# A change to a kernel

A Trainium2 kernel in raw Bass for eight cores. Each change is traced through the code before it is run; then its result is given, and at the end why.

## The inputs

From the reference program:

~~~python
D_MODEL = 1024
BATCH = 1
SEQ = 1024
DEPTH = 1
CHUNK = 64
NORM_EPS = 1e-6
NEG_INF = -1e30
SWA_HEADS = 8
SWA_KV_HEADS = 2
SWA_HEAD_DIM = 64
SWA_WINDOW = 128
SWA_WINDOW_CHUNKS = SWA_WINDOW // CHUNK
DIFF_HEADS = 4
DIFF_HEAD_DIM = 64
DIFF_Q_BLOCK = 128
A_Q = SWA_HEADS * SWA_HEAD_DIM
A_KV = SWA_KV_HEADS * SWA_HEAD_DIM
B_QK = DIFF_HEADS * 2 * DIFF_HEAD_DIM
B_V = DIFF_HEADS * 2 * DIFF_HEAD_DIM
N_BRANCHES = 2
GATE_W = N_BRANCHES * D_MODEL
SPLIT_WIDTHS = (A_Q, A_KV, A_KV, B_QK, B_QK, B_V, GATE_W)
IN_WIDTH = sum(SPLIT_WIDTHS)
PEER_HEADS = 8
PEER_N_KEYS = 128
PEER_EXPERTS = PEER_N_KEYS * PEER_N_KEYS
PEER_QUERY_DIM = 256
PEER_HALF = PEER_QUERY_DIM // 2
PEER_TOPK = 16
PEER_TOKEN_BLOCK = 128
kernel_name = "hybrid_swa_sink_diffattn_peer_block"
_drawn_inputs = setup_inputs
def setup_inputs(seed: int = 0) -> dict:
    key = jax.random.key(seed)
    ks = jax.random.split(key, 18)
    D = D_MODEL
    nrm = lambda k, shape, s: jax.random.normal(k, shape, jnp.float32) * s
    return {
        "x": nrm(ks[0], (BATCH, SEQ, D), 1.0),
        "norm_mix_g": 1.0 + nrm(ks[1], (DEPTH, D), 0.02),
        "w_in": nrm(ks[2], (DEPTH, D, IN_WIDTH), D ** -0.5),
        "gate_bias": nrm(ks[3], (DEPTH, GATE_W), 0.1),
        "sinks": nrm(ks[4], (DEPTH, SWA_HEADS), 0.5),
        "diff_lambda": nrm(ks[5], (DEPTH, 4, DIFF_HEAD_DIM), 0.1),
        "diff_subln_g": 1.0 + nrm(ks[6], (DEPTH, 2 * DIFF_HEAD_DIM), 0.02),
        "w_up_a": nrm(ks[7], (DEPTH, A_Q, D), A_Q ** -0.5),
        "w_up_b": nrm(ks[8], (DEPTH, B_V, D), B_V ** -0.5),
        "w_out": nrm(ks[9], (DEPTH, D, D), D ** -0.5),
        "norm_ffn_g": 1.0 + nrm(ks[10], (DEPTH, D), 0.02),
        "peer_wq": nrm(ks[11], (DEPTH, D, PEER_HEADS * PEER_QUERY_DIM), D ** -0.5),
        "peer_subkeys": nrm(ks[12], (DEPTH, PEER_HEADS, 2, PEER_N_KEYS, PEER_HALF), PEER_HALF ** -0.5),
        "peer_u": nrm(ks[13], (DEPTH, PEER_EXPERTS, D), D ** -0.5),
        "peer_v": nrm(ks[14], (DEPTH, PEER_EXPERTS, D), PEER_HEADS ** -0.5),
        "norm_final_g": 1.0 + nrm(ks[15], (D,), 0.02),
    }
def setup_inputs(seed=0):
    import zlib
    import numpy as np
    out = dict(_drawn_inputs(seed))
    spreads = {}
    factors = {'sinks': 6.239, 'diff_subln_g': 3.192, 'norm_final_g': 8.196, 'norm_ffn_g': 3.649}
    for name, (base, spread) in spreads.items():
        noise = np.random.default_rng([zlib.crc32(name.encode()), seed]).standard_normal(out[name].shape)
        drawn = base * np.exp(spread * noise) if base else spread * noise
        out[name] = __import__('jax').numpy.asarray(drawn.astype(out[name].dtype))
    for name, factor in factors.items():
        out[name] = (out[name] * factor).astype(out[name].dtype)
    return out
~~~

## The kernel

This version passes the check below. Parts that the changes do not touch are left out, as marked.

~~~python
import numpy as np
import concourse.bass as bass
from concourse import mybir
from concourse.alu_op_type import AluOpType as ALU
F32 = mybir.dt.float32
F32R = mybir.dt.float32r
U32 = mybir.dt.uint32
ACT = mybir.ActivationFunctionType
AX = mybir.AxisListType
CORES = 8
P = 128
D = 1024
T = 1024
KT = D // P
SLOTS = T // P
WC = 256
CHUNK, HD = 64, 64
EPS = 1e-6
LAMBDA_INIT = 0.2
SWA_HEADS, DIFF_HEADS = 8, 4
QA, KA, VA, QB, KB, VB, GL = 0, 512, 640, 768, 1280, 1792, 2304
PH, NK, TOPK = 8, 128, 16
EXPERTS = NK * NK
PICKS = PH * TOPK
SHORT = TOPK // 2
CANDS = TOPK + (TOPK - 1) * SHORT
LOWEST = -3.0e38
CHUNKS = ([("V", 0), ("Q", 0), ("Q", 1), ("Q", 2), ("Q", 3), ("SW", 0), ("V", 1), ("K", 0), ("K", 1)]
          + [("G", c) for c in range(8)] + [("U", c) for c in range(4)] + [("O", c) for c in range(4)]
          + [("W", h) for h in range(PH)])
NUMBER = {c: n for n, c in enumerate(CHUNKS)}
LATE = NUMBER["G", 0]
SPLIT = [n for n, (kind, _) in enumerate(CHUNKS) if kind not in "UW"]
SPLIT_KB = [64, 80, 96, 8]
RAW_KB = [128, 136, 144, 24, 32, 40, 48, 112, 120, 80]
EARLY_RAW = 3
LATE_RAW = [0, 1, 2, 3, 0, 1, 4, 5, 6, 2, 3, 0, 1, 4, 5, 6, 7, 8, 2, 3, 0, 1, 4, 9]
KEYS = [(0, 0), (0, 1), (1, 0), (1, 1), (2, 0), (3, 0), (2, 1), (3, 1)]
NEAR_USED = KEYS.index((3, 0)) + 1
def split_slot(n):
    if n < LATE:
        return n % 3 if n < NUMBER["K", 0] else 1 - (n - NUMBER["K", 0])
    return (1, 3, 0)[(SPLIT.index(n) - LATE) % 3]
def before_split(n):
    before = [m for m in SPLIT if m < n and split_slot(m) == split_slot(n)]
    return before[-1] if before else None
def raw_slot(n):
    if n < LATE:
        return n % EARLY_RAW
    return LATE_RAW[n - LATE]
def raw_loads(n):
    return 16 * sum(raw_slot(m) == raw_slot(n) for m in range(n + 1))
Q_BANKS = (4, 5, 0, 6)
RSTD_GROUPS = [slice(0, 2), slice(2, SLOTS)]
FOURS = PICKS // 4 - 3
_sizes = [4] * FOURS + [2, 2] + [1] * (PICKS - 4 * FOURS - 4)
GROUPS = [(sum(_sizes[:i]), sum(_sizes[:i + 1])) for i in range(len(_sizes))]
GROUP_OF = [i for i, (a, b) in enumerate(GROUPS) for _ in range(a, b)]
ROW_KB = [56, 112, 152, 160, 168, 64, 72, 88, 8, 16, 120, 24, 32, 40]
ROWS, NEW_ROWS = len(ROW_KB), 11
DIAGS = 4
FRONT = [("gain", 0), ("low", 0), ("split_first", 0), ("gain", 1), ("split_first", 1), ("low", 1), ("gain", 2)]
_between = {
    4: [("square", 0)],
    5: [("split", 1), ("split", 2), ("square", 1), ("rstd", 0), ("value_out", 0)]}
for _s in range(SLOTS):
    FRONT += [("value", 0, _s)]
    if _s + 3 < SLOTS:
        FRONT += [("gain", _s + 3)]
    if _s + 2 < SLOTS:
        FRONT += [("low", _s + 2)]
    FRONT += _between.get(_s, [])
_O = NUMBER["O", 0]
FRONT += [
# ... lines 75 to 105 left out
BACK = []
# ... lines 107 to 121 left out
def used_wait(eng, sems, n):
    kind, c = CHUNKS[n]
    sem, value = {"V": ("v_sum", 4 * c + 4), "Q": ("q_sum", c + 1), "SW": ("swa_kv_sum", 1), "K": ("k_sum", 4 * c + 4),
                  "G": ("gate_sum", c + 1), "U": ("up_sum", c + 1), "O": ("out_sum", c + 1),
                  "W": ("q2_sum", c + 1)}[kind]
    eng.wait_ge(sems[sem], value)
def f32(ap):
    return ap.bitcast(F32)
def rep(ap, axis, n):
    ap = ap.unsqueeze(axis)
    return ap.broadcast_to([n if a == axis else c for a, c in enumerate(ap.shape)])
def three_pass(nc, out, ah, al, bh, bl, first, last):
    nc.tensor.matmul(out, ah, bh, start=first, stop=False)
    nc.tensor.matmul(out, ah, bl, start=False, stop=False)
    return nc.tensor.matmul(out, al, bh, start=False, stop=last)
def build_program(nc):
    def dram(name, shape, kind="ExternalInput"):
        return nc.dram_tensor(name, shape, F32, kind=kind).ap()
# ... lines 140 to 144 left out
    experts = dram("experts", (EXPERTS, 2 * D))
# ... lines 146 to 154 left out
    out_d = dram("out", (P, D), "ExternalOutput")
    def at(name, kb, shape, dtype=F32):
        return nc.alloc_sbuf_tensor_at(name, shape, dtype, offset=16512 + int(kb * 1024))
    bank = nc.alloc_psum_tensor("banks", [P, 8, 512], F32)
# ... lines 159 to 187 left out
    bias = at("gate_bias_sb", 180, [P, 2 * D])
# ... lines 189 to 198 left out
    gain_final = at("gain_final", 203, [P, D])
    rows = [at(f"expert_rows{s}", kb, [P, 2 * D]) for s, kb in enumerate(ROW_KB)]
    y = at("y", 100, [P, D])
    q2T = [at(f"q2T{u}", 192 + u, [P, 2, P]) for u in range(2)]
# ... lines 203 to 208 left out
    expert, gate_w, hidden, act, act_w = (
        at(n, kb, [P, PICKS], U32 if n == "expert" else F32)
        for n, kb in (("expert", 199), ("gate_w", 199.5), ("hidden", 200), ("act", 200.5), ("act_w", 201)))
    top = at("top", 201.5, [P, 2, TOPK])
    top_i = at("top_index", 201.625, [P, 2, TOPK], U32)
    top_f = at("top_index_f", 201.75, [P, 2, TOPK])
    best = at("best", 201.875, [P, TOPK])
    best_i = at("best_index", 201.9375, [P, TOPK], U32)
    place = at("place", 202, [P, TOPK])
    rank_i = at("rank_i", 202.0625, [P, TOPK], U32)
    rank = at("rank", 202.125, [P, 2, TOPK])
    begin = at("row_begin", 202.25, [P, TOPK])
    found = at("found", 202.3125, [P, 2, TOPK])
    best_e = at("best_exp", 202.4375, [P, TOPK])
    best_n = at("best_norm", 202.5, [P, 2])
    expert_f = at("expert_f", 202.5625, [P, TOPK])
    last_f = at("last_rows_f", 202.625, [P, 2])
    last_uv = at("last_rows", 202.65625, [P, 2], U32)
    ss, sd, rs = (at(n, 207.5 + kb, [P, 16]) for n, kb in (("sumsq_sb", 0), ("std_sb", 0.0625), ("rstd_sb", 0.125)))
    eps = at("eps", 207.6875, [P, 1])
    iota = at("iota16_sb", 207.75, [P, TOPK])
    lam = at("lambda_small", 207.8125, [P, 8])
    g_sub = at("subln_gain", 198, [P, P])
    mx, ng, sm, rc, es, sink = (at(n, 198.5 + m / 32, [P, SWA_HEADS]) for m, n in
                                enumerate(("max", "negmax", "sum", "recip", "sink_term", "sink")))
    mx_d, ng_d, sm_d, rc_d = (at(n, 198.6875 + m / 32, [P, DIFF_HEADS, 2]) for m, n in
                              enumerate(("max_d", "negmax_d", "sum_d", "recip_d")))
    ratio = at("ratio", 198.8125, [P, DIFF_HEADS])
    lam_in = at("lambda_parts", 196, [P, 4, HD])
    lam_prod = at("lambda_products", 197, [P, 2, HD])
    rs_diag = at("rstd_diag", 203, [P, SLOTS, P])
    ones = at("ones", 175, [P, P])
    g_mix = at("mix_gain", 207.71875, [P, KT])
    S = {}
    def sem(*names):
        for n in names:
            S[n] = nc.alloc_semaphore(n)
    x_in = [nc.alloc_semaphore(f"x_in{s}") for s in range(SLOTS)]
    w_in = [nc.alloc_semaphore(f"w_in{s}") for s in range(len(RAW_KB))]
    xT_in = [nc.alloc_semaphore(f"x_turned_in{s}") for s in range(SLOTS)]
    row_in = [nc.alloc_semaphore(f"row_in{s}") for s in range(ROWS)]
    sem("ident_in", "gain_in", "first_in", "small_in", "swa_tab_in", "gate_bias_in", "subkeys_in", "x_own_in", "gain_ffn_in", "diff_tab_in",
        "gain_final_in", "last_v_in", "stored", "eps_set",
        "sumsq", "std", "rs_diag_made", "rstd_k_out", "x_hi", "first_hi", "w_hi", "v_out", "q_out", "qT_out", "swa_kv_out", "kT_swa_out", "lam_exp", "swa_exped",
        "swa_t_out",
        "k_hi", "q_hi", "exped", "t_out", "head_std", "sig_done", "oT_out", "mT_hi", "x1_squared", "std2", "x_ps", "x2T_out",
        "q2T_out", "keys_out",
        "best_exped", "gelued", "diag_made", "std3",
        "dve", "rstd", "ones_set", "k_scaled", "k_out", "q_lo", "x_gained", "x_lo", "first_lo", "w_lo", "lam_sum", "swa_masked", "o_swa", "masked", "weighed", "o_out",
        "head_squared", "o_ready", "gate_added", "merged", "mT_lo", "x1_added", "x1_summed", "x1_gained", "rstd2", "best_in", "picked",
        "dotted", "act_weighed", "acc_summed", "normed",
        "spread", "v_sum", "q_sum", "q_turned", "swa_kv_sum", "k_turned", "swa_scored", "swa_turned", "swa_valued", "k_sum", "scored",
        "turned", "valued", "gate_sum", "o_turned", "up_sum", "m_turned", "out_sum", "x2_turned", "q2_sum",
        "key_scored", "half_added", "added")
    x_ps = bank[:, 0:2, :].rearrange("p b c -> p (b c)")
    with nc.Block() as block:
        @block.sync
        def _(eng):
            def load(n):
                before = [m for m in range(n) if raw_slot(m) == raw_slot(n)]
                if before and before[-1] in SPLIT:
                    eng.wait_ge(S["w_lo"], SPLIT.index(before[-1]) + 1)
                elif before:
                    used_wait(eng, S, before[-1])
                eng.dma_start(raw[raw_slot(n)][:, :, :], weights[n]).then_inc(w_in[raw_slot(n)], 16)
            def load_x(s):
                eng.dma_start(x_raw[s][:, :], x_rows[s]).then_inc(x_in[s], 16)
            def load_xT(s):
                eng.dma_start(xg[s][:, :, :], x_turned[s]).then_inc(xT_in[s], 16)
            load_xT(0)
            eng.dma_start(g_mix[:, :], mix_gain).then_inc(S["gain_in"], 16)
            half = KT // 2
            eng.dma_start(raw[0][:, :half, :], weights[0][:, :half, :]).then_inc(S["first_in"], 16)
            load_xT(1)
            eng.dma_start(raw[0][:, half:, :], weights[0][:, half:, :]).then_inc(w_in[0], 16)
            for s in range(2, SLOTS):
                load_xT(s)
            load(1)
# ... lines 287 to 294 left out
            eng.dma_start(g_sub[:, :], subln_g.partition_broadcast(P)).then_inc(S["small_in"], 16)
            eng.wait_ge(S["x_lo"], SLOTS)
            load_x(2)
            load(4)
# ... lines 299 to 302 left out
            for s in range(5, SLOTS):
                if s == SLOTS - 1:
                    eng.wait_ge(S["sumsq"], 1)
                load_x(s)
            eng.dma_start(swa_tab[:, :, :], swa_bias).then_inc(S["swa_tab_in"], 16)
            eng.dma_start(diff_tab[:, :], diff_bias[0]).then_inc(S["diff_tab_in"], 16)
            load(7)
            eng.wait_ge(S["swa_masked"], 1)
            eng.dma_start(bias[:, :], gate_bias.partition_broadcast(P)).then_inc(S["gate_bias_in"], 16)
            for n in range(8, LATE + EARLY_RAW):
                load(n)
            eng.wait_ge(S["spread"], 1)
            eng.dma_start(gain_final[:, :], gains["norm_final_g"].partition_broadcast(P)).then_inc(S["gain_final_in"], 16)
            def load_table(h):
                eng.wait_ge(S["masked"], h)
                eng.dma_start(diff_tab[:, :], diff_bias[h]).then_inc(S["diff_tab_in"], 16)
# ... lines 319 to 332 left out
            eng.dma_start(x_own[:, :], x_rows[0]).then_inc(S["x_own_in"], 16)
            for n in range(NUMBER["U", 2], NUMBER["O", 3]):
                load(n)
            eng.wait_ge(S["valued"], DIFF_HEADS)
            for n in (NUMBER["W", 0], NUMBER["W", 1], NUMBER["O", 3], NUMBER["W", 2], NUMBER["W", 3]):
                load(n)
            used_wait(eng, S, NUMBER["G", 7])
            eng.dma_start(skT[:, :, :], subkeys).then_inc(S["subkeys_in"], 16)
            for n in range(NUMBER["W", 4], NUMBER["W", PH - 1]):
                load(n)
            used_wait(eng, S, NUMBER["O", 1])
            load(NUMBER["W", PH - 1])
            for b in range(2):
                half = slice(b * 512, (b + 1) * 512)
                eng.wait_ge(S["normed"], b + 1)
                eng.dma_start(out_d[:, half], y[:, half]).then_inc(S["stored"], 16)
            eng.wait_ge(S["stored"], 32)
        @block.gpsimd
        def _(eng):
            for j in range(PICKS):
                if j < 2:
                    eng.wait_ge(S["picked"], j + 1)
                elif j == SHORT or j % TOPK == 0:
                    eng.wait_ge(S["picked"], j // TOPK + 3)
                if ROW_KB[j % ROWS] == RAW_KB[raw_slot(NUMBER["W", 1])] and j < ROWS:
                    used_wait(eng, S, NUMBER["W", 1])
                if j == NEW_ROWS:
                    used_wait(eng, S, len(CHUNKS) - 1)
                if j >= ROWS:
                    eng.wait_ge(S["added"], j - ROWS + 1)
                if j == PICKS - 1:
                    eng.wait_ge(S["picked"], PH + 3)
                if j < PICKS - 1:
                    eng.indirect_dma_start(rows[j % ROWS][:, :], None, experts,
                                           bass.IndirectOffsetOnAxis(expert[:, j:j + 1], 0)).then_inc(row_in[j % ROWS], 16)
                else:
                    for i, came in enumerate((row_in[j % ROWS], S["last_v_in"])):
                        eng.indirect_dma_start(rows[j % ROWS][:, i * D:(i + 1) * D], None,
                                               experts.rearrange("e (i d) -> (e i) d", i=2),
                                               bass.IndirectOffsetOnAxis(last_uv[:, i:i + 1], 0)).then_inc(came, 16)
        @block.tensor
        def _(eng):
            def two(t, s, k):
                return t[:, s, 0, k, :], t[:, s, 1, k, :]
            def turn(pairs):
                for dst, src in pairs:
                    last = nc.tensor.transpose(dst, src, ident)
                return last
            def project(chunk, to, left, k0=0, k1=KT, start=True, stop=True):
                n = NUMBER[chunk]
                eng.wait_ge(w_in[raw_slot(n)], raw_loads(n))
                for k in range(k0, k1):
                    last = nc.tensor.matmul(to, left[:, k, :], raw[raw_slot(n)][:, k, :], start=start and k == k0,
                                            stop=stop and k == k1 - 1)
                return last
            def out(c, k0, k1):
                n = NUMBER["O", c]
                u = split_slot(n)
                eng.wait_ge(S["w_lo"], SPLIT.index(n) + 1)
                eng.wait_ge(S["mT_lo"], k1 // 2)
                for k in range(k0, k1):
                    last = three_pass(nc, bank[:, c % 2, 0:WC], mT[:, 0, k, :], mT[:, 1, k, :], wh[u][:, k, :],
                                      wl[u][:, k, :], k == 0, k == KT - 1)
                return last
            def query2(h, i, to, k0, k1):
                n = NUMBER["W", h]
                eng.wait_ge(w_in[raw_slot(n)], raw_loads(n))
                for k in range(k0, k1):
                    last = nc.tensor.matmul(to, raw[raw_slot(n)][:, k, i * P:(i + 1) * P], x2T[:, k, :], start=k == 0,
                                            stop=k == KT - 1)
                return last
            for step, *a in FRONT + BACK:
# ... lines 405 to 617 left out
                    else:
                        eng.wait_ge(S["subkeys_in"], 16)
                    for i in range(2):
                        last = nc.tensor.matmul(bank[:, 7, i * P:(i + 1) * P], q2T[h % 2][:, i, :],
                                                skT[:, 2 * h + i, :], start=True, stop=True)
                    last.then_inc(S["key_scored"], 1)
                elif step == "dots_x":
                    for b in range(2):
                        nc.tensor.matmul(bank[:, 2 + b, :], ident, x1[:, b * 512:(b + 1) * 512], start=True, stop=False)
                elif step == "add":
                    j = a[0]
                    eng.wait_ge(S["diag_made"], j + 1)
                    if j == PICKS - 1:
                        eng.wait_ge(S["last_v_in"], 16)
                    for b in range(2):
                        last = nc.tensor.matmul(bank[:, 2 + b, :], diag[j % DIAGS][:, :],
                                                rows[j % ROWS][:, D + b * 512:D + (b + 1) * 512],
                                                start=False, stop=j == PICKS - 1)
                        if j == PICKS - 1 and b == 0:
                            last.then_inc(S["half_added"], 1)
                    last.then_inc(S["added"], 1)
        @block.scalar
        def _(eng):
            def copy(dst, src, name, scale=1.0):
                nc.scalar.activation(dst, src, ACT.Copy, scale=scale).then_inc(S[name], 1)
            eng.wait_ge(S["eps_set"], 1)
            nc.scalar.activation(sd[:, 15:16], eps[:, :], ACT.Sqrt)
            for step, *a in FRONT + BACK:
                if step == "gain":
                    s = a[0]
                    eng.wait_ge(S["x_gained"], s + 1)
                    copy(xT[:, s, 0, :, :], xg[s][:, :, :], "x_hi")
                elif step == "split_first" and a[0] == 0:
                    eng.wait_ge(S["first_in"], 16)
                    copy(wh[0][:, :KT // 2, :], raw[0][:, :KT // 2, :], "first_hi")
                    eng.wait_ge(w_in[0], 16)
                    copy(wh[0][:, KT // 2:, :], raw[0][:, KT // 2:, :], "w_hi")
                elif step == "square":
                    s = a[0]
                    eng.wait_ge(x_in[s], 16)
                    if s:
                        eng.wait_ge(S["sumsq"], s)
                    nc.scalar.activation(squares[:, :], x_raw[s][:, :], ACT.Square,
                                         accum_out=ss[:, s:s + 1]).then_inc(S["sumsq"], 1)
                elif step == "rstd":
                    group = RSTD_GROUPS[a[0]]
                    eng.wait_ge(S["sumsq"], group.stop)
                    nc.scalar.activation(sd[:, group], ss[:, group], ACT.Sqrt, bias=eps[:, :],
                                         scale=1.0 / D).then_inc(S["std"], 1)
                elif step in ("split", "split_high"):
                    n = a[0]
# ... lines 669 to 673 left out
                    elif n == 2:
                        eng.wait_ge(S["x_lo"], SLOTS)
                    copy(wh[split_slot(n)][:, :, :], raw[raw_slot(n)][:, :, :], "w_hi")
                elif step == "value_out":
# ... lines 678 to 735 left out
                elif step == "key_out":
                    h, half = a
                    t = slice(half * 512, (half + 1) * 512)
                    eng.wait_ge(S["k_scaled"], KEYS.index((h, half)) + 1)
                    copy(kh[h % 2][:, t], ks[h % 2][:, t], "k_hi")
                elif step == "turn_w":
# ... lines 742 to 748 left out
                elif step == "head_norm":
                    eng.wait_ge(S["head_squared"], DIFF_HEADS)
                    nc.scalar.activation(sd[:, 8:12], ss[:, 8:12], ACT.Sqrt, bias=eps[:, :],
                                         scale=1.0 / (2 * HD)).then_inc(S["head_std"], 1)
                elif step == "turn_o":
                    b = a[0]
# ... lines 755 to 765 left out
                elif step == "residual":
# ... lines 767 to 769 left out
                    nc.scalar.activation(squares2[:, w], x1[:, w], ACT.Square,
                                         accum_out=ss[:, 12 + c:13 + c]).then_inc(S["x1_squared"], 1)
                elif step == "norm2" and a[0] == 0:
                    eng.wait_ge(S["x1_summed"], 1)
                    nc.scalar.activation(sd[:, 12:13], ss[:, 8:9], ACT.Sqrt, bias=eps[:, :],
                                         scale=1.0 / D).then_inc(S["std2"], 1)
                elif step == "turn_x2":
                    c = a[0]
# ... lines 778 to 792 left out
                elif step == "shares":
                    h = a[0]
                    eng.wait_ge(S["best_in"], h + 1)
                    eng.wait_ge(S["rstd2"], 1)
                    nc.scalar.activation(best_e[:, :], best_e[:, :], ACT.Exp, scale=rs[:, 12:13],
                                         accum_out=best_n[:, 0:1]).then_inc(S["best_exped"], 1)
                elif step == "gelu":
                    g = slice(*GROUPS[a[0]])
                    eng.wait_ge(S["dotted"], GROUPS[a[0]][1])
                    nc.scalar.activation(act[:, g], hidden[:, g], ACT.Gelu, scale=rs[:, 12:13]).then_inc(S["gelued"], 1)
                elif step == "add":
                    j = a[0]
                    eng.wait_ge(S["act_weighed"], GROUP_OF[j] + 1)
                    if j >= DIAGS:
                        eng.wait_ge(S["added"], j - DIAGS + 1)
                    nc.scalar.activation(diag[j % DIAGS][:, :], ident, ACT.Copy,
                                         scale=act_w[:, j:j + 1]).then_inc(S["diag_made"], 1)
            nc.scalar.activation(sd[:, 14:15], eps[:, :], ACT.Sqrt)
            for b in range(2):
                if b:
                    eng.wait_ge(S["added"], PICKS)
                else:
                    eng.wait_ge(S["half_added"], 1)
                nc.scalar.activation(squares2[:, b * 512:(b + 1) * 512], bank[:, 2 + b, :], ACT.Square,
                                     accum_out=ss[:, 9 + b:10 + b]).then_inc(S["sumsq"], 1)
            eng.wait_ge(S["acc_summed"], 1)
            nc.scalar.activation(sd[:, 13:14], ss[:, 11:12], ACT.Sqrt, bias=eps[:, :], scale=1.0 / D).then_inc(S["std3"], 1)
        @block.vector
        def _(eng):
            links = [0]
            def link(ins):
                links[0] += 1
                ins.then_inc(S["dve"], 1)
                eng.wait_ge(S["dve"], links[0])
            def minus(dst, src, hi, name):
                nc.vector.tensor_tensor(dst, src, f32(hi), ALU.subtract).then_inc(S[name], 1)
            def first_picks():
                link(nc.vector.tensor_copy(top_f[:, :, 0:SHORT], top_i[:, :, 0:SHORT]))
                link(nc.vector.scalar_tensor_tensor(out=expert_f[:, 0:1], in0=top_f[:, 0, 0:1], scalar=float(NK),
                                                    in1=top_f[:, 1, 0:1], op0=ALU.mult, op1=ALU.add))
                nc.vector.tensor_copy(expert[:, 0:1], expert_f[:, 0:1]).then_inc(S["picked"], 1)
                sums = cand[:, 0:SHORT * SHORT]
                link(nc.vector.tensor_tensor(sums.rearrange("p (a b) -> p a b", b=SHORT), rep(top[:, 0, 0:SHORT], 2, SHORT),
                                             rep(top[:, 1, 0:SHORT], 1, SHORT), ALU.add))
                link(nc.vector.max(best[:, 0:SHORT], sums))
                link(nc.vector.max_index(best_i[:, 0:SHORT], best[:, 0:SHORT], sums))
# ... lines 839 to 848 left out
                link(nc.vector.scalar_tensor_tensor(out=expert_f[:, 0:SHORT], in0=found[:, 0, 0:SHORT], scalar=float(NK),
                                                    in1=found[:, 0, SHORT:TOPK], op0=ALU.mult, op1=ALU.add))
                nc.vector.tensor_copy(expert[:, 1:SHORT], expert_f[:, 1:SHORT]).then_inc(S["picked"], 1)
            def top16(n, values, left_of, out, out_i, midway=None):
                for r in range(n):
                    last = nc.vector.max(out(r)[:, 0:8], values(r))
# ... lines 855 to 868 left out
                link(last)
            nc.vector.memset(eps[:, :], EPS).then_inc(S["eps_set"], 1)
            for step, *a in FRONT + BACK:
                if step == "gain":
# ... lines 873 to 876 left out
                    nc.vector.tensor_tensor(xg[s][:, :, :], xg[s][:, :, :], rep(g_mix[:, :], 2, P),
                                            ALU.mult).then_inc(S["x_gained"], 1)
                elif step == "low":
                    s = a[0]
# ... lines 881 to 888 left out
                elif step == "rstd":
                    group = RSTD_GROUPS[a[0]]
                    eng.wait_ge(S["std"], a[0] + 1)
                    nc.vector.reciprocal(rs[:, group], sd[:, group]).then_inc(S["rstd"], 1)
                elif step in ("split", "split_low"):
                    n, u = a[0], split_slot(a[0])
                    eng.wait_ge(S["w_hi"], SPLIT.index(n) + 1)
                    minus(wl[u][:, :, :], raw[raw_slot(n)][:, :, :], wh[u][:, :, :], "w_lo")
                elif step == "key_out":
# ... lines 898 to 904 left out
                    nc.vector.tensor_tensor(ks[h % 2][:, t], bank[:, 4 + i % 2, :], rstd_k[:, t],
                                            ALU.mult).then_inc(S["k_scaled"], 1)
                elif step == "key_low":
                    h, half = a
                    t = slice(half * 512, (half + 1) * 512)
                    eng.wait_ge(S["k_hi"], KEYS.index((h, half)) + 1)
                    minus(kl[h % 2][:, t], ks[h % 2][:, t], kh[h % 2][:, t], "k_out")
                elif step == "query_split":
                    eng.wait_ge(S["q_hi"], 1)
                    minus(ql[:, :, :], qT[:, 4:8, :], qh[:, :, :], "q_lo")
                elif step == "lambda" and a[0] == 0:
                    eng.wait_ge(S["small_in"], 64)
                    for m in range(2):
                        nc.vector.tensor_tensor_reduce(
                            out=lam_prod[:, m, :], in0=lam_in[:, 2 * m, :], in1=lam_in[:, 2 * m + 1, :], scale=1.0,
                            scalar=0.0, op0=ALU.mult, op1=ALU.add, accum_out=lam[:, m:m + 1]).then_inc(S["lam_sum"], 1)
                    link(nc.vector.tensor_scalar(g_sub[:, :], g_sub[:, :], 1.0 - LAMBDA_INIT, None, ALU.mult))
                elif step == "lambda":
# ... lines 923 to 927 left out
                elif step == "swa_scores":
# ... lines 929 to 936 left out
                    nc.vector.tensor_tensor(es[:, :], sink[:, :], mx[:, :], ALU.subtract)
                    nc.vector.tensor_scalar(ng[:, :], mx[:, :], -1.0, None, ALU.mult).then_inc(S["swa_masked"], 1)
                elif step == "swa_softmax":
                    eng.wait_ge(S["swa_exped"], 1)
                    link(nc.vector.tensor_tensor(sm[:, :], sm[:, :], es[:, :], ALU.add))
                    link(nc.vector.reciprocal(rc[:, :], sm[:, :]))
                elif step == "swa_values":
                    eng.wait_ge(S["swa_valued"], 1)
                    nc.vector.tensor_tensor(o[:, 0:512].rearrange("p (h e) -> p h e", e=HD),
                                            bank[:, 7, :].rearrange("p (h e) -> p h e", e=HD),
                                            rep(rc[:, :], 2, HD), ALU.mult).then_inc(S["o_swa"], 1)
                elif step == "scores":
                    h = a[0]
# ... lines 950 to 960 left out
                    link(last)
                    nc.vector.tensor_scalar(ng_d[:, h, :], mx_d[:, h, :], -1.0, None, ALU.mult).then_inc(S["masked"], 1)
                elif step == "softmax":
                    h = a[0]
# ... lines 965 to 970 left out
                    nc.vector.scalar_tensor_tensor(out=s2[:, 0, :], in0=s2[:, 1, :], scalar=ratio[:, h:h + 1],
                                                   in1=s2[:, 0, :], op0=ALU.mult, op1=ALU.add).then_inc(S["weighed"], 1)
                elif step == "attend":
                    h = a[0]
                    oh = o[:, (4 + h) * P:(5 + h) * P]
                    eng.wait_ge(S["valued"], h + 1)
                    nc.vector.tensor_scalar(oh, bank[:, 7, h * P:(h + 1) * P], rc_d[:, h, 0:1], None,
                                            ALU.mult).then_inc(S["o_out"], 1)
                    eng.wait_ge(S["o_out"], h + 1)
                    nc.vector.tensor_tensor_reduce(out=bank[:, 7, h * P:(h + 1) * P], in0=oh, in1=oh, scale=1.0, scalar=0.0,
                                                   op0=ALU.mult, op1=ALU.add,
                                                   accum_out=ss[:, 8 + h:9 + h]).then_inc(S["head_squared"], 1)
                elif step == "gate_out":
                    c = a[0]
# ... lines 985 to 987 left out
                    nc.vector.scalar_tensor_tensor(
                        out=sig[:, c // 4, (c % 4) * WC:(c % 4 + 1) * WC], in0=bank[:, 4 + c % 2, 0:WC],
                        scalar=rs[:, 0:1], in1=bias[:, c * WC:(c + 1) * WC], op0=ALU.mult,
                        op1=ALU.add).then_inc(S["gate_added"], 1)
                elif step == "head_norm":
                    eng.wait_ge(S["head_std"], 1)
# ... lines 994 to 999 left out
                elif step == "merge":
# ... lines 1001 to 1004 left out
                    link(nc.vector.tensor_tensor(sig[:, :, w], sig[:, :, w],
                                                 bank[:, 2 + c, :].rearrange("p (b n) -> p b n", b=2), ALU.mult))
                    nc.vector.tensor_tensor(merged[:, w], sig[:, 0, w], sig[:, 1, w], ALU.add).then_inc(S["merged"], 1)
                elif step == "low_m":
                    c = a[0]
# ... lines 1010 to 1013 left out
                elif step == "residual":
# ... lines 1015 to 1017 left out
                    if c == 0:
                        eng.wait_ge(S["x_own_in"], 16)
                        eng.wait_ge(S["gain_ffn_in"], 16)
                    nc.vector.tensor_tensor(x1[:, w], bank[:, c % 2, 0:WC], x_own[:, w], ALU.add).then_inc(S["x1_added"], 1)
                    eng.wait_ge(S["x1_added"], c + 1)
                    nc.vector.tensor_tensor(x1g[:, w], x1[:, w], gain_ffn[:, w], ALU.mult).then_inc(S["x1_gained"], 1)
                elif step == "norm2" and a[0] == 0:
                    eng.wait_ge(S["x1_squared"], 4)
                    nc.vector.tensor_reduce(ss[:, 8:9], ss[:, 12:16], axis=AX.X, op=ALU.add).then_inc(S["x1_summed"], 1)
                elif step == "norm2":
                    eng.wait_ge(S["std2"], 1)
                    nc.vector.reciprocal(rs[:, 12:13], sd[:, 12:13]).then_inc(S["rstd2"], 1)
                elif step == "keys":
                    h = a[0]
# ... lines 1032 to 1034 left out
                elif step == "sums":
# ... lines 1036 to 1040 left out
                    top16(1, lambda r: cand[:, :], lambda r: cand_left[:, :], lambda r: best[:, :], lambda r: best_i[:, :])
                    nc.vector.tensor_scalar(best_e[:, :], best[:, :], best[:, 0:1], None,
                                            ALU.subtract).then_inc(S["best_in"], 1)
                elif step == "picks":
                    h = a[0]
                    nc.vector.tensor_copy(place[:, :], best_i[:, :])
                    link(nc.vector.tensor_scalar(rank_i[:, :], best_i[:, :], float(SHORT), 0.0, ALU.subtract, ALU.max))
                    link(nc.vector.tensor_single_scalar(rank_i[:, :], rank_i[:, :], 3, ALU.logical_shift_right))
                    link(nc.vector.tensor_copy(rank[:, 0, :], rank_i[:, :]))
                    link(nc.vector.scalar_tensor_tensor(out=begin[:, :], in0=rank[:, 0, :], scalar=1.0, in1=rank[:, 0, :],
                                                        op0=ALU.min, op1=ALU.add))
                    link(nc.vector.scalar_tensor_tensor(out=rank[:, 1, :], in0=begin[:, :], scalar=-float(SHORT),
                                                        in1=place[:, :], op0=ALU.mult, op1=ALU.add))
                    ranked = hot[:, :, :, :].rearrange("p q k r -> p (q k) r")
                    link(nc.vector.tensor_tensor(ranked, rep(rank[:, :, :].rearrange("p q k -> p (q k)"), 2, TOPK),
                                                 rep(iota[:, :], 1, 2 * TOPK), ALU.is_equal))
                    link(nc.vector.tensor_tensor(hot[:, :, :, :], hot[:, :, :, :], rep(top_f[:, :, :], 2, TOPK), ALU.mult))
                    link(nc.vector.tensor_reduce(found[:, :, :].rearrange("p q k -> p (q k)"), ranked, axis=AX.X,
                                                 op=ALU.add))
                    link(nc.vector.scalar_tensor_tensor(out=expert_f[:, :], in0=found[:, 0, :], scalar=float(NK),
                                                        in1=found[:, 1, :], op0=ALU.mult, op1=ALU.add))
                    first = 0 if h else SHORT
                    nc.vector.tensor_copy(expert[:, h * TOPK + first:(h + 1) * TOPK],
                                          expert_f[:, first:]).then_inc(S["picked"], 1)
                    if h == PH - 1:
                        for i in range(2):
                            last = nc.vector.tensor_scalar(last_f[:, i:i + 1], expert_f[:, TOPK - 1:], 2.0, float(i),
                                                           ALU.mult, ALU.add)
                        link(last)
                        nc.vector.tensor_copy(last_uv[:, :], last_f[:, :]).then_inc(S["picked"], 1)
                elif step == "shares":
                    h = a[0]
                    eng.wait_ge(S["best_exped"], h + 1)
                    link(nc.vector.reciprocal(best_n[:, 1:2], best_n[:, 0:1]))
                    link(nc.vector.tensor_scalar(gate_w[:, h * TOPK:(h + 1) * TOPK], best_e[:, :], best_n[:, 1:2], None,
                                                 ALU.mult))
                elif step == "dot":
                    j = a[0]
                    u = rows[j % ROWS][:, 0:D]
                    if j == 0:
                        eng.wait_ge(S["x_ps"], 1)
                    eng.wait_ge(row_in[j % ROWS], 16 * (j // ROWS) + 16)
                    nc.vector.tensor_tensor_reduce(out=u, in0=u, in1=x_ps, scale=1.0, scalar=0.0, op0=ALU.mult,
                                                   op1=ALU.add, accum_out=hidden[:, j:j + 1]).then_inc(S["dotted"], 1)
                elif step == "weigh":
                    g = slice(*GROUPS[a[0]])
                    eng.wait_ge(S["gelued"], a[0] + 1)
                    nc.vector.tensor_tensor(act_w[:, g], act[:, g], gate_w[:, g], ALU.mult).then_inc(S["act_weighed"], 1)
            eng.wait_ge(S["sumsq"], SLOTS + 2)
            nc.vector.tensor_tensor(ss[:, 11:12], ss[:, 9:10], ss[:, 10:11], ALU.add).then_inc(S["acc_summed"], 1)
            eng.wait_ge(S["std3"], 1)
            link(nc.vector.reciprocal(rs[:, 13:14], sd[:, 13:14]))
            eng.wait_ge(S["gain_final_in"], 16)
            for b in range(2):
                half = slice(b * 512, (b + 1) * 512)
                nc.vector.scalar_tensor_tensor(out=y[:, half], in0=bank[:, 2 + b, :], scalar=rs[:, 13:14],
                                               in1=gain_final[:, half], op0=ALU.mult, op1=ALU.mult).then_inc(S["normed"], 1)
def bias_tables(core):
    q = np.arange(P)[:, None]
    k = np.concatenate([np.arange(P), np.arange(P) - P])[None, :]
    behind = q // CHUNK - k // CHUNK
    seen = ((behind == 0) | (behind == 1)) & (k + core * P >= 0)
    swa = np.stack([np.where(seen, -8 * 2.0 ** -(h + 1) * np.abs(q - k), -8e30) for h in range(SWA_HEADS)], 1)
    k = (np.arange(P)[None, :] - P * np.arange(SLOTS)[:, None]).reshape(1, T)
    seen = (k // CHUNK <= q // CHUNK) & (k + core * P >= 0)
    diff = np.stack([np.where(seen, -8 * 2.0 ** (-2 * (h + 1)) * np.abs(q - k), -8e30) for h in range(DIFF_HEADS)], 0)
    return swa.astype(np.float32), diff.astype(np.float32)
def weight_chunks(w_in, w_up_a, w_up_b, w_out, peer_wq):
    swa_q = [QA + h * HD + d for j in range(4) for h in (j, 4 + j) for d in range(HD)]
# ... lines 1110 to 1142 left out
    for core in range(CORES):
# ... lines 1144 to 1152 left out
~~~

## The check

Each version is built for the chip and then run in the instruction-level simulator with its race detector on. The run must end, and the outputs must be finite and agree with the reference within bounds. A version can fail by a data race, a semaphore race, a deadlock, NaN or inf, wrong values, a read of memory that it has not written, or a refusal by the build. The simulator fills memory that was never written with NaN and refuses most reads of bytes that still belong to an earlier tile.

## Change 1, to the kernel above

~~~diff
--- before.py
+++ after.py
@@ -59,6 +59,7 @@
 ROW_KB = [56, 112, 152, 160, 168, 64, 72, 88, 8, 16, 120, 24, 32, 40]
 ROWS, NEW_ROWS = len(ROW_KB), 11
 DIAGS = 4
+LAST = 3
 FRONT = [("gain", 0), ("low", 0), ("split_first", 0), ("gain", 1), ("split_first", 1), ("low", 1), ("gain", 2)]
 _between = {
     4: [("square", 0)],
@@ -222,8 +223,8 @@
     best_e = at("best_exp", 202.4375, [P, TOPK])
     best_n = at("best_norm", 202.5, [P, 2])
     expert_f = at("expert_f", 202.5625, [P, TOPK])
-    last_f = at("last_rows_f", 202.625, [P, 2])
-    last_uv = at("last_rows", 202.65625, [P, 2], U32)
+    last_f = at("last_rows_f", 202.625, [P, 2, LAST])
+    last_uv = at("last_rows", 202.65625, [P, 2, LAST], U32)
     ss, sd, rs = (at(n, 207.5 + kb, [P, 16]) for n, kb in (("sumsq_sb", 0), ("std_sb", 0.0625), ("rstd_sb", 0.125)))
     eps = at("eps", 207.6875, [P, 1])
     iota = at("iota16_sb", 207.75, [P, TOPK])
@@ -247,16 +248,17 @@
     w_in = [nc.alloc_semaphore(f"w_in{s}") for s in range(len(RAW_KB))]
     xT_in = [nc.alloc_semaphore(f"x_turned_in{s}") for s in range(SLOTS)]
     row_in = [nc.alloc_semaphore(f"row_in{s}") for s in range(ROWS)]
+    last_v_in = [nc.alloc_semaphore(f"last_v_in{i}") for i in range(LAST)]
     sem("ident_in", "gain_in", "first_in", "small_in", "swa_tab_in", "gate_bias_in", "subkeys_in", "x_own_in", "gain_ffn_in", "diff_tab_in",
-        "gain_final_in", "last_v_in", "stored", "eps_set",
+        "gain_final_in", "stored", "eps_set",
         "sumsq", "std", "rs_diag_made", "rstd_k_out", "x_hi", "first_hi", "w_hi", "v_out", "q_out", "qT_out", "swa_kv_out", "kT_swa_out", "lam_exp", "swa_exped",
         "swa_t_out",
         "k_hi", "q_hi", "exped", "t_out", "head_std", "sig_done", "oT_out", "mT_hi", "x1_squared", "std2", "x_ps", "x2T_out",
         "q2T_out", "keys_out",
-        "best_exped", "gelued", "diag_made", "std3",
+        "best_exped", "gelued", "diag_made", "std3", "normed_first",
         "dve", "rstd", "ones_set", "k_scaled", "k_out", "q_lo", "x_gained", "x_lo", "first_lo", "w_lo", "lam_sum", "swa_masked", "o_swa", "masked", "weighed", "o_out",
         "head_squared", "o_ready", "gate_added", "merged", "mT_lo", "x1_added", "x1_summed", "x1_gained", "rstd2", "best_in", "picked",
-        "dotted", "act_weighed", "acc_summed", "normed",
+        "dotted", "act_weighed", "half_sum", "gained", "rstd3", "normed",
         "spread", "v_sum", "q_sum", "q_turned", "swa_kv_sum", "k_turned", "swa_scored", "swa_turned", "swa_valued", "k_sum", "scored",
         "turned", "valued", "gate_sum", "o_turned", "up_sum", "m_turned", "out_sum", "x2_turned", "q2_sum",
         "key_scored", "half_added", "added")
@@ -342,13 +344,12 @@
                 load(n)
             used_wait(eng, S, NUMBER["O", 1])
             load(NUMBER["W", PH - 1])
-            for b in range(2):
-                half = slice(b * 512, (b + 1) * 512)
-                eng.wait_ge(S["normed"], b + 1)
-                eng.dma_start(out_d[:, half], y[:, half]).then_inc(S["stored"], 16)
+            eng.wait_ge(S["normed"], 1)
+            eng.dma_start(out_d[:, 512:], y[:, 512:]).then_inc(S["stored"], 16)
             eng.wait_ge(S["stored"], 32)
         @block.gpsimd
         def _(eng):
+            half_rows = experts.rearrange("e (i d) -> (e i) d", i=2)
             for j in range(PICKS):
                 if j < 2:
                     eng.wait_ge(S["picked"], j + 1)
@@ -360,16 +361,19 @@
                     used_wait(eng, S, len(CHUNKS) - 1)
                 if j >= ROWS:
                     eng.wait_ge(S["added"], j - ROWS + 1)
-                if j == PICKS - 1:
+                if j == PICKS - LAST:
                     eng.wait_ge(S["picked"], PH + 3)
-                if j < PICKS - 1:
+                if j < PICKS - LAST:
                     eng.indirect_dma_start(rows[j % ROWS][:, :], None, experts,
                                            bass.IndirectOffsetOnAxis(expert[:, j:j + 1], 0)).then_inc(row_in[j % ROWS], 16)
                 else:
-                    for i, came in enumerate((row_in[j % ROWS], S["last_v_in"])):
-                        eng.indirect_dma_start(rows[j % ROWS][:, i * D:(i + 1) * D], None,
-                                               experts.rearrange("e (i d) -> (e i) d", i=2),
-                                               bass.IndirectOffsetOnAxis(last_uv[:, i:i + 1], 0)).then_inc(came, 16)
+                    r = j - PICKS + LAST
+                    eng.indirect_dma_start(rows[j % ROWS][:, 0:D], None, half_rows,
+                                           bass.IndirectOffsetOnAxis(last_uv[:, 0, r:r + 1], 0)).then_inc(row_in[j % ROWS], 16)
+            for r in range(LAST):
+                j = PICKS - LAST + r
+                eng.indirect_dma_start(rows[j % ROWS][:, D:2 * D], None, half_rows,
+                                       bass.IndirectOffsetOnAxis(last_uv[:, 1, r:r + 1], 0)).then_inc(last_v_in[r], 16)
         @block.tensor
         def _(eng):
             def two(t, s, k):
@@ -627,8 +631,8 @@
                 elif step == "add":
                     j = a[0]
                     eng.wait_ge(S["diag_made"], j + 1)
-                    if j == PICKS - 1:
-                        eng.wait_ge(S["last_v_in"], 16)
+                    if j >= PICKS - LAST:
+                        eng.wait_ge(last_v_in[j - PICKS + LAST], 16)
                     for b in range(2):
                         last = nc.tensor.matmul(bank[:, 2 + b, :], diag[j % DIAGS][:, :],
                                                 rows[j % ROWS][:, D + b * 512:D + (b + 1) * 512],
@@ -815,8 +819,14 @@
                     eng.wait_ge(S["half_added"], 1)
                 nc.scalar.activation(squares2[:, b * 512:(b + 1) * 512], bank[:, 2 + b, :], ACT.Square,
                                      accum_out=ss[:, 9 + b:10 + b]).then_inc(S["sumsq"], 1)
-            eng.wait_ge(S["acc_summed"], 1)
-            nc.scalar.activation(sd[:, 13:14], ss[:, 11:12], ACT.Sqrt, bias=eps[:, :], scale=1.0 / D).then_inc(S["std3"], 1)
+            eng.wait_ge(S["sumsq"], SLOTS + 2)
+            eng.wait_ge(S["half_sum"], 1)
+            nc.scalar.activation(sd[:, 13:14], ss[:, 10:11], ACT.Sqrt, bias=ss[:, 11:12], scale=1.0 / D).then_inc(S["std3"], 1)
+            eng.wait_ge(S["rstd3"], 1)
+            eng.wait_ge(S["gained"], 1)
+            copy(y[:, 0:512], y[:, 0:512], "normed_first", rs[:, 13:14])
+            eng.wait_ge(S["normed_first"], 1)
+            eng.dma_start(out_d[:, 0:512], y[:, 0:512]).then_inc(S["stored"], 16)
         @block.vector
         def _(eng):
             links = [0]
@@ -1064,10 +1074,10 @@
                                           expert_f[:, first:]).then_inc(S["picked"], 1)
                     if h == PH - 1:
                         for i in range(2):
-                            last = nc.vector.tensor_scalar(last_f[:, i:i + 1], expert_f[:, TOPK - 1:], 2.0, float(i),
+                            last = nc.vector.tensor_scalar(last_f[:, i, :], expert_f[:, TOPK - LAST:], 2.0, float(i),
                                                            ALU.mult, ALU.add)
                         link(last)
-                        nc.vector.tensor_copy(last_uv[:, :], last_f[:, :]).then_inc(S["picked"], 1)
+                        nc.vector.tensor_copy(last_uv[:, :, :], last_f[:, :, :]).then_inc(S["picked"], 1)
                 elif step == "shares":
                     h = a[0]
                     eng.wait_ge(S["best_exped"], h + 1)
@@ -1086,15 +1096,21 @@
                     g = slice(*GROUPS[a[0]])
                     eng.wait_ge(S["gelued"], a[0] + 1)
                     nc.vector.tensor_tensor(act_w[:, g], act[:, g], gate_w[:, g], ALU.mult).then_inc(S["act_weighed"], 1)
-            eng.wait_ge(S["sumsq"], SLOTS + 2)
-            nc.vector.tensor_tensor(ss[:, 11:12], ss[:, 9:10], ss[:, 10:11], ALU.add).then_inc(S["acc_summed"], 1)
+            def gained(b):
+                half = slice(b * 512, (b + 1) * 512)
+                nc.vector.tensor_tensor(y[:, half], bank[:, 2 + b, :], gain_final[:, half], ALU.mult).then_inc(S["gained"], 1)
+            eng.wait_ge(S["gain_final_in"], 16)
+            eng.wait_ge(S["half_added"], 1)
+            gained(0)
+            eng.wait_ge(S["sumsq"], SLOTS + 1)
+            nc.vector.tensor_scalar(ss[:, 11:12], ss[:, 9:10], 1.0 / D, EPS, ALU.mult, ALU.add).then_inc(S["half_sum"], 1)
+            eng.wait_ge(S["added"], PICKS)
+            gained(1)
             eng.wait_ge(S["std3"], 1)
-            link(nc.vector.reciprocal(rs[:, 13:14], sd[:, 13:14]))
-            eng.wait_ge(S["gain_final_in"], 16)
-            for b in range(2):
-                half = slice(b * 512, (b + 1) * 512)
-                nc.vector.scalar_tensor_tensor(out=y[:, half], in0=bank[:, 2 + b, :], scalar=rs[:, 13:14],
-                                               in1=gain_final[:, half], op0=ALU.mult, op1=ALU.mult).then_inc(S["normed"], 1)
+            nc.vector.reciprocal(rs[:, 13:14], sd[:, 13:14]).then_inc(S["rstd3"], 1)
+            eng.wait_ge(S["rstd3"], 1)
+            eng.wait_ge(S["gained"], 2)
+            nc.vector.tensor_scalar(y[:, 512:], y[:, 512:], rs[:, 13:14], None, ALU.mult).then_inc(S["normed"], 1)
 def bias_tables(core):
     q = np.arange(P)[:, None]
     k = np.concatenate([np.arange(P), np.arange(P) - P])[None, :]
~~~

### Trace

1. Hunks in order.
- `LAST = 3` added.
- `last_f`, `last_uv` grow from [P,2] to [P,2,3], at 202.625 and 202.65625 KB.
- Semaphores: `last_v_in` becomes three; `acc_summed` goes; `normed_first`, `half_sum`, `gained`, `rstd3` come.
- Sync queue: stores only columns 512 and up, then waits for `stored` 32.
- GpSimd: rows 125 to 127 use half-row gathers, the u halves in the loop and the v halves after it.
- Tensor: adds 125 to 127 wait on `last_v_in[r]`.
- Scalar tail: sqrt takes `ss[:, 11:12]` as bias, then scales y[0:512] and stores it.
- Vector picks: writes 2x3 indices.
- Vector tail: `gained(0)`, half sum, `gained(1)`, reciprocal, scaling of y[512:].

2. Do the grown tiles meet? [P,2,3] of four bytes is 24 bytes. 202.65625 - 202.625 is 0.03125 KB, which is 32 bytes, so `last_f` ends before `last_uv`. `last_uv` ends 24 bytes later, well below `gain_final` at 203. No printed tile lies in between. The growth is harmless.

3. Are the indices right? `last_f[:, i, :]` receives `expert_f[:, 13:]` times 2 plus i, shape [P,3] on both sides. For head 7 those ranks are picks 125, 126 and 127. `half_rows` has row 2e for u and 2e+1 for v, so `last_uv[:, 0, r]` names u and `last_uv[:, 1, r]` names v. The values stay below 32768, exact in fp32. The offset operand is [P,1], like `expert[:, j:j+1]`.

4. Do the gathers wait for their indices? `picked` counts 1 for pick 0, 2 for picks 1 to 7, then 3 for head 0's second half, up to 10 for head 7. The `last_uv` copy makes 11. At j = 125 GpSimd waits for PH + 3 = 11. The copy itself follows `link(last)`. Trips 126, 127 and the v loop come later on the same sequencer, so they inherit the wait.

5. Can a late gather overwrite live rows? Slots: 125 % 14 = 13, 126 % 14 = 0, 127 % 14 = 1. Before issue, `added` must reach 112, 113 and 114, so rows 111, 112 and 113 have been consumed. A middle trip, j = 60 in slot 4, waits for 47, consuming row 46 of slot 4. The v loads have no own wait but come after all three. The dot for 125 reads and writes columns 0:D, while the v gather writes D:2D. These are disjoint bytes.

6. Do the row counts hold? j = 125 expects `row_in[13]` at 16*8 + 16 = 144: picks 13, 27, ..., 125 are nine gathers, hence 144. j = 127 in slot 1: 1, 15, ..., 127 are ten, and 16*9 + 16 = 160. Each v half has its own semaphore, and the PE waits on it for r = 0, 1, 2 before its matmuls. One increment of 16 meets each wait.

7. Norm arithmetic: `ss[:, 11]` becomes ss9/D + EPS, and the sqrt computes ss10/D plus that. This equals the former mean plus EPS. `sumsq` reaches 8 from the slot squares, then 9 and 10 in the tail. Vector waits for 9 before reading ss9. Scalar waits for 10 before reading ss10, and for `half_sum` before using the bias. Both operands are ready.

8. Does the tail form a cycle? Scalar waits for `half_sum`, which needs `half_added` and `sumsq` 9, both earlier on their engines. Vector then waits for `added` 128 and `std3`. Scalar waits for `rstd3`, which Vector produces next with no further need of Scalar. No cycle exists.

9. Are y and the stores ordered? `gained` 1 marks y[0:512]. Scalar waits for it and for `rstd3`, scales in place, waits for `normed_first`, then issues its DMA. Vector waits for `gained` 2 before scaling the upper half, and `normed` 1 releases Sync. Both stores add 16 to `stored`, and only both together meet 32. The output columns are disjoint.

10. y[0:512] is now written before the last matmul of bank 3 has finished. That matmul reads diag slot 3 and row slot 1, at 112 to 120 KB. y lies at 100 to 104 KB, so the row is clear. The addresses of `diag` and `squares2` are in omitted lines and stay undecided.

11. `gain_final_in` is waited for before `gained(0)`, so the removed combined loop's wait has moved rather than vanished. The `tensor_tensor` has one PSUM input, which is legal. `Copy` with a [P,1] scale is the same form as the diagonal builder. The Scalar queue may issue a plain DMA.

12. Who reads bank 2 once it is complete? Scalar: `eng.wait_ge(S["half_added"], 1)`, then Square of `bank[:, 2, :]`. Vector: `eng.wait_ge(S["half_added"], 1)`, then `gained(0)` with `bank[:, 2 + b, :]`, b = 0. Both wait for the same increment. Is there another edge? Scalar's square needs nothing from Vector. Vector's `sumsq` 9 wait stands after `gained(0)`. Before the change, Vector touched the bank only after `std3`, behind both squares, and that ordering is gone. Each reads 512 columns over all 128 partitions, so the windows coincide.

13. Bank 3: Scalar's square with b = 1 waits for `added` 128, and so does `gained(1)`. The preceding `sumsq` 9 wait orders only the first square. The second is unordered with `gained(1)`, so the same pairing occurs again.

14. Do two reads matter? The Trainium skill's page "PSUM — Partial Sum Buffer" states that ScalarE and VectorE on one bank and quadrant at once collide, reads against reads included, with wrong data for colliding readers and an error status. The bytes are not modified by either, so a detector that looks only for a writer would see nothing here. By the chip's rule this is a bank conflict.

15. Weighing: gathers, counts, formula, stores and the wait graph all hold on the printed lines. What remains is the unordered Scalar and Vector access to bank 2, met first after `half_added`, then to bank 3 after `added` 128. Both engines are released together, so overlap is likely rather than remote. The forecast is a PSUM bank conflict, with real doubt over whether the check counts two readers.

Verdict before the run: it fails with a data race (chance of passing: 42 in 100).

### Result

The version failed with a data race.

~~~text
PsumBankConflict: PSUM bank conflict (core 0): Activation READ(banks) and the earlier DVE READ(banks) both use PSUM bank 2, partitions 0-31, and nothing orders them: the earlier instruction is DVE instruction #736 and engine Activation is only synchronized with DVE instructions through #735.
Prior Instruction I-4737 : DVE TensorTensor wait:S[half_added]>=1 out=[dt.float32@y_138_set:[[1024, 128], [1, 512]]] in=[dt.float32@banks_set+1024:[[4096, 128], [1, 512]], dt.float32@gain_final_123_set:[[1024, 128], [1, 512]]] op=AluOpType.mult  update:S[gained]++1
Current Instruction I-3622 : ACT Activation wait:S[half_added]>=1 out=[dt.float32@squares2_121_set:[[1024, 128], [1, 512]], dt.float32@sumsq_sb_169_set+9:[[16, 128], [1, 1]]] in=[dt.float32@banks_set+1024:[[4096, 128], [1, 512]], 0, 1, 0] func=ActivationFunctionType.Square  update:S[sumsq]++1
~~~

## Trying a fix

Step 12 found this fault: the message's DVE #736 is `gained(0)`, the Activation READ is the b = 0 Square, both on bank 2 behind `half_added`. Step 13 names the bank 3 twin. Each Square must precede its product, so waits on `sumsq` 9 and 10 belong before the products.

~~~diff
--- before.py
+++ after.py
@@ -1102,8 +1102,9 @@
             eng.wait_ge(S["gain_final_in"], 16)
             eng.wait_ge(S["half_added"], 1)
+            eng.wait_ge(S["sumsq"], SLOTS + 1)
             gained(0)
-            eng.wait_ge(S["sumsq"], SLOTS + 1)
             nc.vector.tensor_scalar(ss[:, 11:12], ss[:, 9:10], 1.0 / D, EPS, ALU.mult, ALU.add).then_inc(S["half_sum"], 1)
             eng.wait_ge(S["added"], PICKS)
+            eng.wait_ge(S["sumsq"], SLOTS + 2)
             gained(1)
             eng.wait_ge(S["std3"], 1)
~~~

Vector reads bank 2 only after `sumsq` 9 and bank 3 only after `sumsq` 10, so each Square is finished first. Both Squares wait only on the tensor engine, and `half_sum` comes before the wait for 10, so no cycle arises. The remaining risk is a fault that the first one hid: `y` is written earlier than before, and the addresses of `diag` and `squares2` are left out. That risk looks small. Chance of passing: 88 in 100.

The patched version passed the check.

The run confirms that the check finds no conflict on bank 2 or bank 3 once the two `sumsq` waits stand before the products; the patched version was not run on a chip. The patch cures the fault and keeps the split tail. It gives up only the overlap of each product with the Square of its own bank. The bank 3 wait was not tested alone. The try says that each Square must precede its product, but the rule asks only for some order: waits on `gained` 1 and 2 before the two Squares would order the banks as well, and on the printed lines they close no cycle. That form was not run.

## Why change 1 failed

The rule is that of the Trainium skill's PSUM page: two different engines on one bank and quadrant at once collide, reads included. That page measured ScalarE-read with VectorE-read raising the error, with colliding readers mostly getting wrong data, so a chip would be harmed when the two overlap; that overlap was not run for this kernel. Before the change, the vector engine waited for `sumsq` SLOTS + 2, and then for `std3`, before it read either bank, so its bank reads came after both squares.

The trace in hindsight. The forecast was right, and steps 12 to 14 decided it. The result settles the doubt left in steps 14 and 15: the check does report two readers. Step 10 left `diag` and `squares2` open because their addresses are in omitted lines; no run reported a conflict on either, and the patched version still writes y[0:512] early, after the first square. The second pair, in step 13, was not reported, since the message shows the bank 2 pair; by the same rule it is the same fault, and the patched version orders it too.

To carry over. When a change moves or adds a PSUM access, or removes a wait before one, check that something orders it against every access by another engine to the same bank and 32-partition quadrant, even if both only read; a shared wait on the matmul orders neither reader after the other.
